# A change to a kernel

A Trainium2 kernel in Tile. Each change is traced through the code before it is run; then its result is given, and at the end why.

## The inputs

From the reference program:

~~~python
D_MODEL = 1024
BATCH = 1
SEQ = 256
DEPTH = 2
N_MIXERS = 2
A_CONFIGS = ((128, 1), (512, 4), (2048, 16))
A_GROUPS = len(A_CONFIGS)
A_HEADS = 16
A_HEAD_DIM = D_MODEL // A_HEADS
A_WIDTH = A_HEADS * A_HEAD_DIM
N_BUCKETS = 32
MAX_DISTANCE = 2048
B_HEADS = 4
B_DK = D_MODEL // 2 // B_HEADS
B_DV = D_MODEL // B_HEADS
B_QK = B_HEADS * B_DK
B_V = B_HEADS * B_DV
B_GATE_RANK = 16
B_TAU = 16.0
B_CHUNK = 64
B_IN = 2 * B_QK + B_V + B_GATE_RANK + B_V
D_FF = 2816
CONV_W = 3
EPS = 1e-6
NEG_INF = -1e30
N_A = (DEPTH + 1) // 2
N_B = DEPTH // 2
kernel_name = "hybrid_dilated_gla_convffn"
_drawn_inputs = setup_inputs
def setup_inputs(seed: int = 0) -> dict:
    key = jax.random.key(seed)
    ks = jax.random.split(key, 24)
    f32 = jnp.float32
    nrm = lambda k, shape, s: jax.random.normal(k, shape, f32) * s
    D = D_MODEL
    return {
        "x": nrm(ks[0], (BATCH, SEQ, D), 1.0),
        "c": nrm(ks[1], (BATCH, D), 1.0),
        "w_in_a": nrm(ks[2], (N_A, D, A_GROUPS * 3 * A_WIDTH), D ** -0.5),
        "w_out_a": nrm(ks[3], (N_A, A_WIDTH, D), A_WIDTH ** -0.5),
        "rel_bias": nrm(ks[4], (N_BUCKETS, A_GROUPS * A_HEADS), 0.5),
        "w_in_b": nrm(ks[5], (N_B, D, B_IN), D ** -0.5),
        "w_gate_b": nrm(ks[6], (N_B, B_GATE_RANK, B_QK), B_GATE_RANK ** -0.5),
        "b_gate_b": nrm(ks[7], (N_B, B_QK), 0.1),
        "gnorm_b": 1.0 + nrm(ks[8], (N_B, B_DV), 0.02),
        "w_out_b": nrm(ks[9], (N_B, B_V, D), B_V ** -0.5),
        "norm_mix": 1.0 + nrm(ks[10], (DEPTH, D), 0.02),
        "norm_ffn": 1.0 + nrm(ks[11], (DEPTH, D), 0.02),
        "w_ada": nrm(ks[12], (DEPTH, D, 6 * D), 0.5 * D ** -0.5),
        "b_ada": nrm(ks[13], (DEPTH, 6 * D), 0.02),
        "w_up": nrm(ks[14], (DEPTH, D, 2 * D_FF), D ** -0.5),
        "conv_w": nrm(ks[15], (DEPTH, CONV_W, 2 * D_FF), CONV_W ** -0.5),
        "conv_b": nrm(ks[16], (DEPTH, 2 * D_FF), 0.02),
        "w_down": nrm(ks[17], (DEPTH, D_FF, D), D_FF ** -0.5),
        "norm_final": 1.0 + nrm(ks[18], (D,), 0.02),
    }
def setup_inputs(seed=0):
    import zlib
    import numpy as np
    out = dict(_drawn_inputs(seed))
    spreads = {}
    factors = {'b_gate_b': 6.001,
     'gnorm_b': 8.0,
     'norm_mix': 6.756,
     'norm_ffn': 6.659,
     'conv_b': 6.834,
     'norm_final': 2.894}
    for name, (base, spread) in spreads.items():
        noise = np.random.default_rng([zlib.crc32(name.encode()), seed]).standard_normal(out[name].shape)
        drawn = base * np.exp(spread * noise) if base else spread * noise
        out[name] = __import__('jax').numpy.asarray(drawn.astype(out[name].dtype))
    for name, factor in factors.items():
        out[name] = (out[name] * factor).astype(out[name].dtype)
    return out
~~~

## The kernel

This version passes the check below.

~~~python
import math
from contextlib import ExitStack, contextmanager
import numpy as np
import concourse.bass as bass
import concourse.tile as tile
from concourse import mybir
from concourse.masks import make_identity
from concourse._compat import with_exitstack
F32 = mybir.dt.float32
EXP_LN = "natural_log_exp_and_others"
F32R = mybir.dt.float32r
U32 = mybir.dt.uint32
AF = mybir.ActivationFunctionType
ALU = mybir.AluOpType
P = 128
D = 1024
T = 256
KT = D // P
E = 64
NPAIR = 8
NG = 3
FF = 2816
NFF = FF // P
NH_B = 4
CH = 64
EPS = 1e-6
NEG = -1e30
CONFIGS = ((128, 1), (512, 4), (2048, 16))
N_BUCKETS = 32
MAX_DISTANCE = 2048
ROWS = ((0, 512), (2, 256), (1, 256))
NROW = 1024
BCOLS = 2 * P + T + 1
C_BADA = 0
C_NMIX = C_BADA + 96
C_NFFN = C_NMIX + 16
C_NFIN = C_NFFN + 16
C_CW = C_NFIN + 8
C_CB = C_CW + 2 * 3 * 44
C_BG = C_CB + 2 * 44
C_GN = C_BG + 4
C_END = C_GN + 2
ADA_ORDER = [x for kt in range(KT) for x in ((0, kt), (1, kt))]
ADA_ORDER += [(2, kt) for kt in range(KT)]
ADA_ORDER += [x for kt in range(KT) for x in ((3, kt), (4, kt))]
ADA_ORDER += [(5, kt) for kt in range(KT)]
@with_exitstack
def trunk(ctx: ExitStack, tc: tile.TileContext, I, out):
    nc = tc.nc
    PSUM = bass.MemoryType.PSUM
    const = ctx.enter_context(tc.tile_pool(name="const", bufs=1))
    state = ctx.enter_context(tc.tile_pool(name="state", bufs=1))
    wraw = ctx.enter_context(tc.tile_pool(name="wraw", bufs=4))
    wspl = ctx.enter_context(tc.tile_pool(name="wspl", bufs=3))
    tmp = ctx.enter_context(tc.tile_pool(name="tmp", bufs=3))
    psum = ctx.enter_context(tc.tile_pool(name="psum", bufs=2, space=PSUM))
    dram = ctx.enter_context(tc.tile_pool(name="dram", bufs=1, space=bass.MemoryType.DRAM))
    cycle = iter("pstpstst" * 1000)
    def bank(name="ps", tag=None):
        tag = tag or next(cycle)
        return psum.tile([P, 512], F32, tag=tag, name=name, bufs={"p": 2, "s": 3, "t": 3}[tag])
    mm = nc.tensor.matmul
    def exp_ln_after(last):
        with tc.issue_after(last.ins):
            nc.scalar.preload_act_table_set(EXP_LN)
    c_row = wspl.tile([P, 2048], F32, tag="whi", name="c_row")
    nc.sync.dma_start(c_row[:1, :D], I["c"])
    x_all = state.tile([P, KT, T], F32, name="x_all")
    x = [x_all[:, kt, :] for kt in range(KT)]
    for i in range(2):
        nc.sync.dma_start(x_all[:, 4 * i : 4 * i + 4, :], I["xT"][:, 4 * i : 4 * i + 4, :])
    small = const.tile([P, C_END], F32, name="small")
    nc.sync.dma_start(small, I["small"])
    def col(at):
        return small[:, at : at + 1]
    ones_row = const.tile([1, P], F32, name="ones_row")
    nc.vector.memset(ones_row, 1.0)
    ones_d = const.tile([P, P], F32, name="ones_d")
    nc.vector.memset(ones_d, 1.0 / D)
    ones_v = const.tile([P, P], F32, name="ones_v")
    nc.vector.memset(ones_v, 1.0 / 256)
    eps = const.tile([P, 1], F32, name="eps")
    nc.vector.memset(eps, EPS)
    ident = const.tile([P, P], F32, name="ident")
    make_identity(nc, ident)
    c_bc = const.tile([P, D], F32, name="c_bc")
    for n in range(2):
        ps = bank("cb", "t")
        mm(ps, ones_row, c_row[:1, 512 * n : 512 * n + 512], start=True, stop=True)
        silu = nc.scalar.activation(c_bc[:, 512 * n : 512 * n + 512], ps, AF.Silu)
    exp_ln_after(silu)
    mod = {}
    def ada_chunk(l, n, engines="vv"):
        raw = wraw.tile([P, 2048], F32, tag="raw", name="ada_raw")
        nc.sync.dma_start(raw, I["w_ada"][l, n])
        for s in range(2):
            piece, kt = ADA_ORDER[2 * n + s]
            dot = tmp.tile([P, 1], F32, tag="dot", name="dot", bufs=4)
            w = raw[:, D * s : D * s + D]
            if engines[s] == "v":
                nc.vector.tensor_tensor_reduce(
                    w, w, c_bc, op0=ALU.mult, op1=ALU.add, scale=1.0, scalar=0.0, accum_out=dot,
                )
            else:
                nc.gpsimd.tensor_tensor(w, w, c_bc, op=ALU.mult)
                nc.scalar.activation(w, w, AF.Identity, accum_out=dot)
            m = state.tile([P, 1], F32, tag=f"mod{l}{piece}{kt}", name="mod")
            b = col(C_BADA + 48 * l + 8 * piece + kt)
            if piece in (1, 4):
                g = col((C_NMIX if piece == 1 else C_NFFN) + 8 * l + kt)
                sc = tmp.tile([P, 1], F32, tag="sc", name="sc", bufs=4)
                nc.vector.tensor_scalar(sc, dot, b, 1.0, op0=ALU.add, op1=ALU.add)
                nc.vector.tensor_tensor(m, sc, g, op=ALU.mult)
            else:
                nc.vector.tensor_tensor(m, dot, b, op=ALU.add)
            mod[l, piece, kt] = m
    last_load = [None]
    def split(src, n, pool=True, dmas=1):
        raw = wraw.tile([P, 2048], F32, tag="raw", name="raw")
        for i in range(dmas):
            c = slice(n * i // dmas, n * (i + 1) // dmas)
            last_load[0] = nc.sync.dma_start(raw[:, c], src[:, c])
        hi = wspl.tile([P, 2048], F32R, tag="whi", name="whi")
        lo = wspl.tile([P, 2048], F32R, tag="wlo", name="wlo")
        for i in range(0, n, n // 2):
            c = slice(i, i + n // 2)
            nc.scalar.copy(hi[:, c], raw[:, c])
        cuts = [0, n // 2, n] if not pool else [0, 3 * n // 8, 3 * n // 4, n]
        for i, (a, b) in enumerate(zip(cuts, cuts[1:])):
            eng = nc.gpsimd if i == 2 else nc.vector
            eng.tensor_tensor(lo[:, a:b], raw[:, a:b], hi[:, a:b].bitcast(F32), op=ALU.subtract)
        return hi, lo
    def mm3(ps, a, b, start, stop):
        mm(ps, a[0], b[0], start=start, stop=False)
        mm(ps, a[0], b[1], start=False, stop=False)
        mm(ps, a[1], b[0], start=False, stop=stop)
    def hpart(name, dt, n=KT):
        return [state.tile([P, T], dt, tag=f"{name}{k}", name=name) for k in range(n)]
    def rstd_of(squares, ones, tag=None):
        ps = bank("ms", tag)
        for i, sq in enumerate(squares):
            mm(ps[:, :T], ones, sq, start=(i == 0), stop=(i == len(squares) - 1))
        ln = tmp.tile([P, T], F32, tag="ln", name="ln", bufs=2)
        nc.scalar.activation(ln, ps[:, :T], AF.Ln, bias=eps[:, 0:1])
        r = tmp.tile([P, T], F32, tag="rstd", name="rstd", bufs=2)
        nc.scalar.activation(r, ln, AF.Exp, scale=-0.5)
        return r
    sums = {}
    def add_square(kt):
        sq = tmp.tile([P, T], F32, tag="sq", name="sq")
        i = nc.scalar.activation(sq, x[kt], AF.Square)
        if kt in (0, KT - 1):
            sums[kt > 0] = sq
        else:
            acc = tmp.tile([P, T], F32, tag="sqacc", name="sqacc")
            (nc.gpsimd if kt < 6 else nc.vector).tensor_tensor(acc, sums[0], sq, op=ALU.add)
            sums[0] = acc
        if kt < 6:
            squared[0] = i
    h_hi, h_lo = hpart("hhi", F32R), hpart("hlo", F32R)
    def by_residue(ap):
        return ap.rearrange("p (i r) -> p r i", r=2)
    def in_order(ap):
        return ap.rearrange("p (r i) -> p i r", r=2)
    def grouped(ap):
        return ap.rearrange("p (r i) -> p r i", r=2)
    chain = {}
    squared = [None, None]
    @contextmanager
    def behind(*those):
        with ExitStack() as st:
            for i in those:
                st.enter_context(tc.issue_after(i.ins))
            yield
    def normed(l, sub, squares=None):
        r = rstd_of(squares or [sums[0], sums[1]], ones_d)
        for kt in range(KT):
            xr = tmp.tile([P, T], F32, tag="xr", name="xr")
            a, sh = mod[l, 3 * sub + 1, kt], mod[l, 3 * sub, kt]
            nc.vector.scalar_tensor_tensor(xr, x[kt], a[:, 0:1], r, op0=ALU.mult, op1=ALU.mult)
            src, hi, lo = xr[:, :], h_hi[kt][:, :], h_lo[kt][:, :]
            if (l, sub) == (0, 0):
                src, hi, lo = by_residue(src), grouped(hi), grouped(lo)
            i = nc.scalar.activation(hi, src, AF.Identity, bias=sh[:, 0:1])
            j = nc.vector.scalar_tensor_tensor(
                lo, src, sh[:, 0:1], hi.bitcast(F32), op0=ALU.add, op1=ALU.subtract
            )
            chain[kt] = i, j
        return [(h_hi[kt], h_lo[kt]) for kt in range(KT)]
    def residual(l, sub, kt, ps):
        g = mod[l, 3 * sub + 2, kt]
        i = nc.vector.scalar_tensor_tensor(x[kt], ps, g[:, 0:1], x[kt], op0=ALU.mult, op1=ALU.add)
        if kt < 6:
            squared[1] = i
    def parts(w, at, n=P):
        return w[0][:, at : at + n], w[1][:, at : at + n]
    tab = const.tile([33, 48], F32, name="tab")
    nc.sync.dma_start(tab[:32, :], I["rel_bias"])
    nc.vector.memset(tab[32:33, :], 1.0)
    oh = wspl.tile([P, 2048], F32, tag="whi", name="oh")
    nc.sync.dma_start(oh[:33, :NROW], I["onehot"])
    rows = wspl.tile([P, 2048], F32, tag="wlo", name="rows")
    rows_d = dram.tile([16, NROW], F32, name="rows_d")
    at_pool = tc.tile_pool(name="att", bufs=2)
    att = at_pool.__enter__()
    def load_bias(u):
        b = att.tile([P, 2, BCOLS], F32, tag="bias", name="bias")
        r = rows_d[:, :]
        for hh in range(2):
            at = r.offset + (2 * u + hh) * NROW
            src = bass.AP(r.tensor, at, [[2, P], [1, T + 1]])
            nc.sync.dma_start(b[:, hh, 2 * P :], src)
            src = bass.AP(r.tensor, at + 512, [[1, P], [256, 2], [1, P]])
            nc.sync.dma_start(b[:, hh, 0 : 2 * P].rearrange("p (g x) -> p g x", g=2), src)
        return b
    sq = att.tile([P, KT, T], F32, tag="bias", name="sq")
    nc.vector.tensor_tensor(sq[:, 0:4, :], x_all[:, 0:4, :], x_all[:, 0:4, :], op=ALU.mult)
    nc.scalar.activation(sq[:, 4:8, :], x_all[:, 4:8, :], AF.Square)
    for n in (4, 2, 1):
        nc.vector.tensor_tensor(sq[:, 0:n, :], sq[:, 0:n, :], sq[:, n : 2 * n, :], op=ALU.add)
    squares = [sq[:, 0, :]]
    at = 0
    for g, n in ROWS:
        ps = bank("rows", "s")
        c = slice(at, at + n)
        mm(ps[:16, :n], tab[:, 16 * g : 16 * g + 16], oh[:33, c], start=True, stop=True)
        nc.scalar.copy(rows[:16, c], ps[:16, :n])
        at += n
    w0 = []
    for kt in range(KT):
        ada_chunk(0, kt)
        w0.append(split(I["w0"][kt], 15 * P, dmas=2))
        if kt == 5:
            with tc.issue_after(last_load[0].ins):
                nc.sync.dma_start(rows_d, rows[:16, :NROW])
    h = normed(0, 0, squares=squares)
    o_hi, o_lo = [], []
    rest = [(0, n) for n in range(8, 24)] + [(1, n) for n in range(24)]
    def next_ada():
        if rest:
            ada_chunk(*rest.pop(0))
    def attend(u, q, k, v, bias):
        p_t = []
        for hh in range(2):
            e = slice(E * hh, E * hh + E)
            p = att.tile([P, 2, 512], F32, tag="prob", name="prob")
            m = tmp.tile([P, 8], F32, tag="m", name="m")
            b = bias[:, hh, :]
            for n in range(2):
                s = bank("s", "s")
                mm(s[:, 0:T], q[0][e, P * n : P * n + P], k[0][e, :], start=True, stop=True)
                for g in (1, 2):
                    c = slice(P * n, P * n + P)
                    mm(s[:, P * g + P : P * g + 2 * P], q[g][e, c], k[g][e, c], start=True, stop=True)
                first = BCOLS - 2 + n
                back = bass.AP(b.tensor, b.offset + first, [b.ap[0], [T - 1 - first, 2], [-1, T]])
                nc.vector.tensor_tensor_reduce(
                    p[:, n, :].rearrange("p (a b) -> p a b", a=2), s.rearrange("p (a b) -> p a b", a=2), back,
                    op0=ALU.add, op1=ALU.max, scale=1.0, scalar=-3e38, accum_out=m[:, n : n + 1],
                )
            nc.vector.tensor_scalar(m[:, 2:4], m[:, 0:2], -1.0, None, op0=ALU.mult)
            for n in range(2):
                nc.scalar.activation(p[:, n, :], p[:, n, :], AF.Exp, bias=m[:, 2 + n : 3 + n],
                                     accum_out=m[:, 4 + n : 5 + n])
            nc.vector.reciprocal(m[:, 6:8], m[:, 4:6])
            dg = att.tile([P, 2, P], F32, tag="dg", name="dg")
            for n in range(2):
                nc.vector.tensor_scalar(dg[:, n, :], ident, m[:, 6 + n : 7 + n], None, op0=ALU.mult)
            pt = att.tile([P, 2, 512], F32, tag="pt", name="pt")
            for n in range(2):
                t = bank("t", "t")
                for j in range(2):
                    keys = by_residue(p[:, j, 0:T])[:, n, :]
                    mm(t[:, P * j : P * j + P], keys, dg[:, j, :], start=True, stop=True)
                for g in (1, 2):
                    mm(t[:, P * g + P : P * g + 2 * P], p[:, n, P * g + P : P * g + 2 * P], dg[:, n, :],
                       start=True, stop=True)
                (nc.vector.tensor_copy if n else nc.scalar.copy)(pt[:, n, :], t)
            p_t.append(pt)
        po = bank("po", "t")
        for n in range(2):
            for hh in range(2):
                mm(po[E * hh : E * hh + E, :T], v[n][:, E * hh : E * hh + E], p_t[hh][:, n, 0:T],
                   start=(n == 0), stop=False)
        for n in range(2):
            for g in (1, 2):
                for hh in range(2):
                    mm(po[E * hh : E * hh + E, P * n : P * n + P],
                       v[n][:, P * g + E * hh : P * g + E * hh + E],
                       p_t[hh][:, n, P * g + P : P * g + 2 * P], start=False, stop=(n == 1 and g == 2))
        hi = att.tile([P, T], F32R, tag=f"ohi{u}", name="ohi", bufs=1)
        lo = att.tile([P, T], F32R, tag=f"olo{u}", name="olo", bufs=1)
        src, hv, lv = in_order(po[:, :T]), *(z.rearrange("p (i r) -> p i r", r=2) for z in (hi, lo))
        nc.scalar.copy(hv, src)
        nc.vector.tensor_tensor(lv, src, hv.bitcast(F32), op=ALU.subtract)
        o_hi.append(hi)
        o_lo.append(lo)
    def evacuate(q, k, g, pq, pk):
        nc.scalar.mul(q[g], pq, 0.125)
        if g == 0:
            nc.vector.tensor_copy(k[g].rearrange("p (i r) -> p i r", r=2), in_order(pk))
        else:
            nc.vector.tensor_copy(k[g], pk)
    for u in range(NPAIR):
        with tc.issue_after(last_load[0].ins):
            bias = load_bias(u)
        q = [att.tile([P, T], F32, tag=f"q{g}", name="q") for g in range(NG)]
        k = [att.tile([P, T], F32, tag=f"k{g}", name="k") for g in range(NG)]
        v = [att.tile([P, NG * P], F32, tag=f"v{t}", name="v") for t in range(2)]
        if u == 0:
            b0 = [bank("pqk", tg) for tg in "ssspp"]
            pqk = [b[:, T * i : T * i + T] for b in b0[:3] for i in range(2)]
            pv = b0[3:]
            b1 = [bank("pqk", "t") for _ in range(3)]
            pqk1 = [b[:, T * i : T * i + T] for b in b1 for i in range(2)]
            for kt in range(KT):
                s, e = kt == 0, kt == KT - 1
                for i in range(2 * NG):
                    mm3(pqk[i][:, :T], parts(w0[kt], P * i), h[kt], s and i % 2 == 0, e and i % 2 == 1)
                wv = parts(w0[kt], 6 * P, NG * P)
                for t in range(2):
                    ht = [y[:, P * t : P * t + P] for y in h[kt]]
                    mm3(pv[t][:, : NG * P], ht, wv, s, e)
                for i in range(2 * NG):
                    mm3(pqk1[i], parts(w0[kt], 9 * P + P * i), h[kt], s and i % 2 == 0, e and i % 2 == 1)
        if u < 2:
            for g in range(NG):
                evacuate(q, k, g, (pqk, pqk1)[u][2 * g], (pqk, pqk1)[u][2 * g + 1])
        else:
            for g in range(NG):
                w = split(I["wqk"][u - 2, g], 2048)
                pqk = bank("pqk", "p")
                pq, pk = pqk[:, :T], pqk[:, T:]
                for kt in range(KT):
                    s, e = kt == 0, kt == KT - 1
                    mm3(pq[:, :T], parts(w, 2 * P * kt), h[kt], s, False)
                    mm3(pk[:, :T], parts(w, 2 * P * kt + P), h[kt], False, e)
                evacuate(q, k, g, pq, pk)
        if u > 0:
            pv = [bank("pv", "p") for _ in range(2)]
            for half in range(2):
                w = split(I["wv"][u - 1, half], 1536)
                for k4 in range(4):
                    kt = 4 * half + k4
                    wv = parts(w, 384 * k4, 384)
                    for t in range(2):
                        ht = [y[:, P * t : P * t + P] for y in h[kt]]
                        mm3(pv[t][:, :384], ht, wv, kt == 0, kt == KT - 1)
        nc.scalar.copy(v[0], pv[0][:, :384])
        nc.vector.tensor_copy(v[1], pv[1][:, :384])
        attend(u, q, k, v, bias)
        if 0 < u < NPAIR - 1:
            for n in range(3):
                next_ada()
    o = list(zip(o_hi, o_lo))
    def project(src, o, l, sub):
        for n in range(4):
            w = split(src[n], 2048)
            ps = [bank("py", "ppst"[n])] * 2
            if n == 3:
                ps[1] = bank("py", "s")
            order = [(kt, i) for kt in range(KT) for i in range(2)]
            if n == 3:
                order.sort(key=lambda x: x[1])
            for kt, i in order:
                mm3(ps[i][:, T * i : T * i + T], parts(w, 2 * P * kt + P * i), o[kt],
                    kt == 0 and (n == 3 or i == 0), kt == KT - 1 and (n == 3 or i == 1))
            for i in range(2):
                residual(l, sub, 2 * n + i, ps[i][:, T * i : T * i + T])
                add_square(2 * n + i)
    project(I["w_out_a"], o, 0, 0)
    at_pool.__exit__(None, None, None)
    def ffn(l):
        h = normed(l, 1)
        with tc.tile_pool(name=f"ffn{l}", bufs=2) as pool:
            g_hi = [pool.tile([P, T], F32R, tag=f"ghi{i}", name="ghi", bufs=1) for i in range(NFF)]
            g_lo = [pool.tile([P, T], F32R, tag=f"glo{i}", name="glo", bufs=1) for i in range(NFF)]
            for i in range(NFF):
                with behind(*((), chain[3], chain[7])[min(i, 2)]):
                    w = split(I["w_up"][l, i], 2048)
                pab = bank("pab")
                pu = [pab[:, :T], pab[:, T:]]
                for kt in range(KT):
                    for s in range(2):
                        mm3(pu[s][:, :T], parts(w, 2 * P * kt + P * s), h[kt], kt == 0 and s == 0, kt == KT - 1 and s == 1)
                ab = []
                for s in range(2):
                    f = i + NFF * s
                    cw = [col(C_CW + 132 * l + 44 * j + f) for j in range(3)]
                    r = pool.tile([P, T], F32, tag=f"r{s}", name="r")
                    u = pu[s]
                    nc.scalar.activation(r, u[:, :T], AF.Identity, scale=cw[2], bias=col(C_CB + 44 * l + f))
                    nc.vector.scalar_tensor_tensor(r[:, 1:T], u[:, 0 : T - 1], cw[1], r[:, 1:T],
                                                   op0=ALU.mult, op1=ALU.add)
                    nc.vector.scalar_tensor_tensor(r[:, 2:T], u[:, 0 : T - 2], cw[0], r[:, 2:T],
                                                   op0=ALU.mult, op1=ALU.add)
                    ab.append(r)
                sa = pool.tile([P, T], F32, tag="sa", name="sa")
                silu = nc.scalar.activation(sa, ab[0], AF.Silu)
                g32 = pool.tile([P, T], F32, tag="g32", name="g32")
                nc.vector.tensor_tensor(g32, sa, ab[1], op=ALU.mult)
                nc.scalar.copy(g_hi[i], g32)
                nc.vector.tensor_tensor(g_lo[i], g32, g_hi[i].bitcast(F32), op=ALU.subtract)
                if i % (3, 5)[l] == 2 and i < 20:
                    with behind(*chain[7]):
                        next_ada()
            exp_ln_after(silu)
            for f2 in range(0, KT, 2):
                pd = [bank("pd") for _ in range(2)]
                for half, f in ((0, 0), (0, 1), (1, 0), (1, 1)):
                    w = split(I["w_down"][l, f2 + f, half], 11 * P)
                    for j in range(11):
                        i = 11 * half + j
                        mm3(pd[f][:, :T], parts(w, P * j), (g_hi[i], g_lo[i]), i == 0, i == NFF - 1)
                for f in range(2):
                    residual(l, 1, f2 + f, pd[f][:, :T])
                    add_square(f2 + f)
                    if l == 0 and f2 < 6:
                        next_ada()
    ffn(0)
    gl_pool = tc.tile_pool(name="gla", bufs=1)
    gla = gl_pool.__enter__()
    def gt(shape, name, dt=F32, bufs=1, tag=None):
        return gla.tile(shape, dt, tag=tag or name, name=name, bufs=bufs)
    nbg = gt([P, NH_B], "nbg")
    nc.vector.tensor_scalar(nbg, small[:, C_BG : C_BG + 4], -1.0, None, op0=ALU.mult)
    keep = gt([P, NH_B * T], "keep", tag="D")
    nc.gpsimd.memset(keep, 1.0)
    nc.gpsimd.memset(keep.rearrange("p (n c) -> p n c", c=CH)[:, :, 0:1], 0.0)
    h = normed(1, 0)
    causal = gt([P, P], "causal")
    nc.sync.dma_start(causal, I["causal"])
    with behind(*squared):
        w_gl = split(I["w_glr"], 7 * 16 + P)
    w_g = gt([16, 512], "w_g")
    nc.sync.dma_start(w_g, I["w_gate"])
    ps = bank("glr")
    for kt in range(KT):
        mm3(ps[:, :T], parts(w_gl, 16 * kt), h[kt], kt == 0, kt == KT - 1)
    glr = gt([16, T], "glr")
    glr_copy = nc.vector.tensor_copy(glr, ps[:16, :T])
    nz = gt([P, NH_B * T], "nz", tag="A")
    for hd in range(NH_B):
        ps = bank("z")
        mm(ps[:, :T], w_g[:, P * hd : P * hd + P], glr, start=True, stop=True)
        nc.scalar.activation(nz[:, T * hd : T * hd + T], ps[:, :T], AF.Identity,
                             scale=-1.0, bias=nbg[:, hd : hd + 1])
    ea = gt([P, NH_B * T], "ea", tag="B")
    nc.scalar.activation(ea, nz, AF.Abs)
    nc.scalar.activation(ea, ea, AF.Exp, scale=-1.0)
    nc.scalar.activation(ea, ea, AF.Ln, bias=1.0)
    sp = gt([P, NH_B * T], "sp", tag="C")
    nc.vector.scalar_tensor_tensor(sp, nz, 0.0, ea, op0=ALU.max, op1=ALU.add)
    cs = gt([P, NH_B * T], "cs")
    nc.vector.tensor_tensor_scan(cs, keep, sp, 0.0, op0=ALU.mult, op1=ALU.add)
    cs3 = cs.rearrange("p (n c) -> p n c", c=CH)
    last = cs3[:, :, CH - 1 : CH]
    e_q, e_k, e_d = (gt([P, NH_B * T], n, tag=t) for n, t in (("e_q", "A"), ("e_k", "B"), ("e_d", "D")))
    nc.scalar.activation(e_q, cs, AF.Exp, scale=-1.0 / 16)
    nc.scalar.activation(e_k, cs, AF.Exp, scale=1.0 / 16)
    dl = gt([P, NH_B * T], "dl", tag="C")
    nc.vector.tensor_tensor(dl.rearrange("p (n c) -> p n c", c=CH), cs3,
                            last.to_broadcast([P, NH_B * 4, CH]), op=ALU.subtract)
    nc.scalar.activation(e_d, dl, AF.Exp, scale=1.0 / 16)
    dec = gt([P, NH_B * 4], "dec")
    nc.scalar.activation(dec, last.rearrange("p n c -> p (n c)"), AF.Exp, scale=-1.0 / 16)
    pv = [[bank("pv", tg) for _ in range(2)] for tg in "ps"]
    for n in range(4):
        with behind(*((chain[7][0], glr_copy) if n else squared)):
            w = split(I["w_v_b"][n], 2048)
            if n:
                next_ada()
        for i in range(2):
            kt = 2 * n + i
            for t in range(2):
                ht = [y[:, P * t : P * t + P] for y in h[kt]]
                for s in range(2):
                    mm3(pv[t][s], ht, parts(w, D * i + 512 * s, 512), kt == 0, kt == KT - 1)
    v = [gt([P, D], f"v{t}") for t in range(2)]
    for t in range(2):
        nc.scalar.copy(v[t][:, 0:512], pv[t][0])
        nc.vector.tensor_copy(v[t][:, 512:D], pv[t][1])
    s_r = []
    for n in range(4):
        w = split(I["w_r_b"][n], 2048)
        pr = bank("pr")
        for kt in range(KT):
            for s in range(2):
                mm3(pr[:, T * s : T * s + T], parts(w, 2 * P * kt + P * s), h[kt],
                    kt == 0 and s == 0, kt == KT - 1 and s == 1)
        r = gt([P, 2, T], f"sr{n}")
        next_ada()
        silu = nc.scalar.activation(r, pr.rearrange("p (a b) -> p a b", a=2), AF.Silu)
        for et in range(2):
            nc.gpsimd.tensor_scalar(r[:, et, :], r[:, et, :], col(C_GN + et), None, op0=ALU.mult)
        s_r.append(r)
    exp_ln_after(silu)
    o = []
    for hd in range(NH_B):
        w = split(I["w_qk_b"][hd], 2048)
        pqk = bank("pqk", "p")
        pq, pk = pqk[:, :T], pqk[:, T:]
        for kt in range(KT):
            mm3(pq, parts(w, 2 * P * kt), h[kt], kt == 0, False)
            mm3(pk, parts(w, 2 * P * kt + P), h[kt], False, kt == KT - 1)
        c = slice(T * hd, T * hd + T)
        q_t, k_t, k_d = (gt([P, T], nm, bufs=2) for nm in ("q_t", "k_t", "k_d"))
        nc.vector.scalar_tensor_tensor(q_t, pq, P ** -0.5, e_q[:, c], op0=ALU.mult, op1=ALU.mult)
        nc.vector.tensor_tensor(k_t, pk, e_k[:, c], op=ALU.mult)
        nc.vector.tensor_tensor(k_d, pk, e_d[:, c], op=ALU.mult)
        a_t = []
        ps = bank("a", "s")
        for t in range(2):
            c = slice(P * t, P * t + P)
            mm(ps[:, c], k_t[:, c], q_t[:, c], start=True, stop=True)
            a = gt([P, P], f"a{t}", bufs=2)
            nc.gpsimd.memset(a, 0.0)
            nc.vector.copy_predicated(a, causal.bitcast(U32), ps[:, c])
            a_t.append(a)
        ps = bank("kdt", "t")
        kd = gt([P, T], "kdT", bufs=2)
        for t in range(2):
            c = slice(P * t, P * t + P)
            nc.tensor.transpose(ps[:, c], k_d[:, c], ident)
        nc.vector.tensor_copy(kd, ps[:, :T])
        vh = slice(T * hd, T * hd + T)
        st = []
        for n in range(3):
            t, r = n // 2, slice(CH * (n % 2), CH * (n % 2) + CH)
            ps = bank("kv", "stt"[n])
            mm(ps[:, :T], kd[r, P * t : P * t + P], v[t][r, vh], start=True, stop=True)
            s = gt([P, T], f"st{n}")
            if n == 0:
                nc.vector.tensor_copy(s, ps[:, :T])
            else:
                nc.vector.scalar_tensor_tensor(s, st[-1], dec[:, 4 * hd + n : 4 * hd + n + 1], ps[:, :T],
                                               op0=ALU.mult, op1=ALU.add)
            st.append(s)
        po = bank("o", "s")
        for et in range(2):
            ev = slice(T * hd + P * et, T * hd + P * et + P)
            for t in range(2):
                d = po[:, T * et + P * t : T * et + P * t + P]
                mm(d, v[t][:, ev], a_t[t], start=True, stop=False)
                for n in range(2 * t, 2 * t + 2):
                    if n:
                        mm(po[:, T * et + CH * n : T * et + CH * n + CH],
                           st[n - 1][:, P * et : P * et + P], q_t[:, CH * n : CH * n + CH],
                           start=False, stop=(n % 2 == 1))
        sq = gt([P, 2 * T], "osq", bufs=2)
        nc.scalar.activation(sq, po, AF.Square)
        acc = gt([P, T], "oacc", bufs=2)
        nc.vector.tensor_tensor(acc, sq[:, 0:T], sq[:, T : 2 * T], op=ALU.add)
        og = gt([P, 2, T], "og", bufs=2)
        nc.vector.tensor_tensor(og, po.rearrange("p (a b) -> p a b", a=2), s_r[hd], op=ALU.mult)
        rr = rstd_of([acc], ones_v, "t")
        for et in range(2):
            i = 2 * hd + et
            on = og[:, et, :]
            nc.vector.tensor_tensor(on, on, rr, op=ALU.mult)
            hi, lo = gt([P, T], f"ohi{i}", F32R), gt([P, T], f"olo{i}", F32R)
            nc.scalar.copy(hi, on)
            nc.vector.tensor_tensor(lo, on, hi.bitcast(F32), op=ALU.subtract)
            o.append((hi, lo))
    project(I["w_out_b"], o, 1, 0)
    gl_pool.__exit__(None, None, None)
    ffn(1)
    with tc.tile_pool(name="fin", bufs=1) as pool:
        y = pool.tile([P, KT, T], F32, name="y")
        xg = pool.tile([P, KT - 1, T], F32, name="xg")
        for kt in range(KT - 1):
            nc.gpsimd.tensor_scalar(xg[:, kt, :], x[kt], col(C_NFIN + kt), None, op0=ALU.mult)
        r = rstd_of([sums[0], sums[1]], ones_d)
        for kt in range(3):
            nc.gpsimd.tensor_tensor(y[:, kt, :], xg[:, kt, :], r, op=ALU.mult)
        for kt in range(3, KT - 1):
            nc.vector.tensor_tensor(y[:, kt, :], xg[:, kt, :], r, op=ALU.mult)
        nc.vector.scalar_tensor_tensor(y[:, 7, :], x[7], col(C_NFIN + 7), r, op0=ALU.mult, op1=ALU.mult)
        for eng, a, b in ((nc.sync, 3, 6), (nc.scalar, 0, 3), (nc.sync, 6, 8)):
            eng.dma_start(out[a:b].rearrange("k p t -> p k t"), y[:, a:b, :])
def _bias_onehot():
    oh = np.zeros((33, NROW), np.float32)
    exact = N_BUCKETS // 2
    at = 0
    for g, size in ROWS:
        window, dilation = CONFIGS[g]
        dist = np.arange(512) - 255 if g == 0 else 2 * (np.arange(256) - 127)
        n = np.maximum(dist, exact).astype(np.float32)
        large = exact + (
            np.log(n / np.float32(exact)) / np.float32(math.log(MAX_DISTANCE / exact)) * np.float32(N_BUCKETS - exact)
        ).astype(np.int32)
        bucket = np.where(dist < exact, dist, np.minimum(large, N_BUCKETS - 1))
        ok = (dist >= 0) & (dist <= window) & (dist % dilation == 0) & (dist < T)
        for j in range(size):
            oh[bucket[j] if ok[j] else 32, at + j] = 1.0 if ok[j] else NEG
        at += size
    return oh
def _laid_out(a):
    A = {}
    def vec(v):
        return v.reshape(-1, P).T
    A["c"] = a["c"]
    A["small"] = np.concatenate(
        [vec(a[n]) for n in ("b_ada", "norm_mix", "norm_ffn", "norm_final", "conv_w", "conv_b", "b_gate_b", "gnorm_b")],
        axis=1,
    )
    A["xT"] = a["x"][0].T.reshape(KT, P, T).transpose(1, 0, 2)
    wa = a["w_ada"].reshape(2, D, 6, KT, P)
    wa = np.stack([wa[:, :, p, k, :] for p, k in ADA_ORDER], axis=1)
    A["w_ada"] = wa.reshape(2, 24, 2, D, P).transpose(0, 1, 4, 2, 3).reshape(2, 24, P, 2 * D)
    A["rel_bias"] = a["rel_bias"]
    A["onehot"] = _bias_onehot()
    w = a["w_in_a"][0].reshape(KT, P, NG, 3, NPAIR, P)
    qk = w[:, :, :, 0:2]
    A["w0"] = np.concatenate(
        [
            qk[:, :, :, :, 0].reshape(KT, P, 6 * P),
            w[:, :, :, 2, 0].reshape(KT, P, 3 * P),
            qk[:, :, :, :, 1].reshape(KT, P, 6 * P),
        ],
        axis=2,
    )
    A["wqk"] = qk[:, :, :, :, 2:].transpose(4, 2, 1, 0, 3, 5).reshape(6, NG, P, 2048)
    A["wv"] = w[:, :, :, 2, 1:].reshape(2, 4, P, NG, 7, P).transpose(4, 0, 2, 1, 3, 5).reshape(7, 2, P, 1536)
    def pairs(w):
        n = w.shape[1] // 256
        return w.reshape(KT, P, n, 256).transpose(2, 1, 0, 3).reshape(n, P, 2048)
    A["w_out_a"] = pairs(a["w_out_a"][0])
    A["w_out_b"] = pairs(a["w_out_b"][0])
    wu = a["w_up"].reshape(2, KT, P, 2, NFF, P)
    A["w_up"] = wu.transpose(0, 4, 2, 1, 3, 5).reshape(2, NFF, P, 2048)
    wd = a["w_down"].reshape(2, 2, 11, P, KT, P)
    A["w_down"] = wd.transpose(0, 4, 1, 3, 2, 5).reshape(2, KT, 2, P, 11 * P)
    wb = a["w_in_b"][0]
    A["w_qk_b"] = wb[:, 0:1024].reshape(KT, P, 2, NH_B, P).transpose(3, 1, 0, 2, 4).reshape(NH_B, P, 2048)
    A["w_v_b"] = wb[:, 1024:2048].reshape(4, 2, P, D).transpose(0, 2, 1, 3).reshape(4, P, 2 * D)
    A["w_glr"] = wb[:, 2048:2064].reshape(KT, P, 16).transpose(1, 0, 2).reshape(P, KT * 16)
    A["w_glr"] = np.pad(A["w_glr"], ((0, 0), (0, P - 16)))
    A["w_r_b"] = pairs(wb[:, 2064:])
    A["w_gate"] = a["w_gate_b"][0]
    s, t = np.arange(P)[:, None], np.arange(P)[None, :]
    A["causal"] = ((s // CH == t // CH) & (s <= t)).astype(np.float32)
    return {k: np.ascontiguousarray(v) for k, v in A.items()}
def build(arrays):
    import concourse.bacc as bacc
    nc = bacc.Bacc("TRN2", target_bir_lowering=False, num_devices=1)
    I = {
        k: nc.dram_tensor(f"in_{k}", v.shape, mybir.dt.from_np(v.dtype), kind="ExternalInput").ap()
        for k, v in arrays.items()
    }
    out = nc.dram_tensor("out_y", (KT, P, T), F32, kind="ExternalOutput").ap()
    with tile.TileContext(nc, schedule_with_timeline_sim=True) as tc:
        trunk(tc, I, out)
    return nc
def kernel(**inputs):
    from concourse.bass_utils import run_bass_kernel_spmd
    arrays = _laid_out({k: np.asarray(v) for k, v in inputs.items()})
    nc = build(arrays)
    r = run_bass_kernel_spmd(nc, [{f"in_{k}": v for k, v in arrays.items()}], core_ids=[0])
    y = r.results[0]["out_y"]
    return np.ascontiguousarray(y.reshape(D, T).T.reshape(1, T, D))
~~~

## The check

Each version is built for the chip and then run in the instruction-level simulator with its race detector on. The run must end, and the outputs must be finite and agree with the reference within bounds. A version can fail by a data race, a semaphore race, a deadlock, NaN or inf, wrong values, a read of memory that it has not written, or a refusal by the build. The simulator fills memory that was never written with NaN and refuses most reads of bytes that still belong to an earlier tile. Tile gives a tile its slot at its first write; tiles of one tag take their slots in the order in which the code first writes them, while other ready work may be reordered; a deadlock over slots is found when the kernel is built.

## Change 1, to the kernel above

~~~diff
--- before.py
+++ after.py
@@ -136,14 +136,15 @@
         mm(ps, a[1], b[0], start=False, stop=stop)
     def hpart(name, dt, n=KT):
         return [state.tile([P, T], dt, tag=f"{name}{k}", name=name) for k in range(n)]
+    norm_ops = []
     def rstd_of(squares, ones, tag=None):
         ps = bank("ms", tag)
         for i, sq in enumerate(squares):
-            mm(ps[:, :T], ones, sq, start=(i == 0), stop=(i == len(squares) - 1))
+            a = mm(ps[:, :T], ones, sq, start=(i == 0), stop=(i == len(squares) - 1))
         ln = tmp.tile([P, T], F32, tag="ln", name="ln", bufs=2)
         nc.scalar.activation(ln, ps[:, :T], AF.Ln, bias=eps[:, 0:1])
         r = tmp.tile([P, T], F32, tag="rstd", name="rstd", bufs=2)
-        nc.scalar.activation(r, ln, AF.Exp, scale=-0.5)
+        norm_ops[:] = a, nc.scalar.activation(r, ln, AF.Exp, scale=-0.5)
         return r
     sums = {}
     def add_square(kt):
@@ -199,10 +200,10 @@
     nc.vector.memset(tab[32:33, :], 1.0)
     oh = wspl.tile([P, 2048], F32, tag="whi", name="oh")
     nc.sync.dma_start(oh[:33, :NROW], I["onehot"])
-    rows = wspl.tile([P, 2048], F32, tag="wlo", name="rows")
     rows_d = dram.tile([16, NROW], F32, name="rows_d")
     at_pool = tc.tile_pool(name="att", bufs=2)
     att = at_pool.__enter__()
+    rows = att.tile([16, NROW], F32, tag="prob", name="rows")
     def load_bias(u):
         b = att.tile([P, 2, BCOLS], F32, tag="bias", name="bias")
         r = rows_d[:, :]
@@ -219,21 +220,21 @@
     for n in (4, 2, 1):
         nc.vector.tensor_tensor(sq[:, 0:n, :], sq[:, 0:n, :], sq[:, n : 2 * n, :], op=ALU.add)
     squares = [sq[:, 0, :]]
-    at = 0
-    for g, n in ROWS:
-        ps = bank("rows", "s")
-        c = slice(at, at + n)
-        mm(ps[:16, :n], tab[:, 16 * g : 16 * g + 16], oh[:33, c], start=True, stop=True)
-        nc.scalar.copy(rows[:16, c], ps[:16, :n])
-        at += n
     w0 = []
     for kt in range(KT):
         ada_chunk(0, kt)
-        w0.append(split(I["w0"][kt], 15 * P, dmas=2))
-        if kt == 5:
-            with tc.issue_after(last_load[0].ins):
-                nc.sync.dma_start(rows_d, rows[:16, :NROW])
+        w0.append(split(I["w0"][kt], 15 * P, dmas=1 if kt else 2))
     h = normed(0, 0, squares=squares)
+    with behind(*norm_ops):
+        at = 0
+        for g, n in ROWS:
+            ps = bank("rows", "s")
+            c = slice(at, at + n)
+            mm(ps[:16, :n], tab[:, 16 * g : 16 * g + 16], oh[:33, c], start=True, stop=True)
+            nc.scalar.copy(rows[:, c], ps[:16, :n])
+            at += n
+    with tc.issue_after(last_load[0].ins):
+        nc.sync.dma_start(rows_d, rows)
     o_hi, o_lo = [], []
     rest = [(0, n) for n in range(8, 24)] + [(1, n) for n in range(24)]
     def next_ada():
@@ -415,6 +416,8 @@
                 for f in range(2):
                     residual(l, 1, f2 + f, pd[f][:, :T])
                     add_square(f2 + f)
+                    if l == 1 and f2 + f < KT - 1:
+                        nc.scalar.mul(x[f2 + f], x[f2 + f], col(C_NFIN + f2 + f))
                     if l == 0 and f2 < 6:
                         next_ada()
     ffn(0)
@@ -565,19 +568,14 @@
     project(I["w_out_b"], o, 1, 0)
     gl_pool.__exit__(None, None, None)
     ffn(1)
-    with tc.tile_pool(name="fin", bufs=1) as pool:
-        y = pool.tile([P, KT, T], F32, name="y")
-        xg = pool.tile([P, KT - 1, T], F32, name="xg")
-        for kt in range(KT - 1):
-            nc.gpsimd.tensor_scalar(xg[:, kt, :], x[kt], col(C_NFIN + kt), None, op0=ALU.mult)
-        r = rstd_of([sums[0], sums[1]], ones_d)
-        for kt in range(3):
-            nc.gpsimd.tensor_tensor(y[:, kt, :], xg[:, kt, :], r, op=ALU.mult)
-        for kt in range(3, KT - 1):
-            nc.vector.tensor_tensor(y[:, kt, :], xg[:, kt, :], r, op=ALU.mult)
-        nc.vector.scalar_tensor_tensor(y[:, 7, :], x[7], col(C_NFIN + 7), r, op0=ALU.mult, op1=ALU.mult)
-        for eng, a, b in ((nc.sync, 3, 6), (nc.scalar, 0, 3), (nc.sync, 6, 8)):
-            eng.dma_start(out[a:b].rearrange("k p t -> p k t"), y[:, a:b, :])
+    r = rstd_of([sums[0], sums[1]], ones_d)
+    for kt in range(2):
+        nc.gpsimd.tensor_tensor(x[kt], x[kt], r, op=ALU.mult)
+    for kt in range(2, KT - 1):
+        nc.vector.tensor_tensor(x[kt], x[kt], r, op=ALU.mult)
+    nc.vector.scalar_tensor_tensor(x[7], x[7], col(C_NFIN + 7), r, op0=ALU.mult, op1=ALU.mult)
+    for eng, a, b in ((nc.sync, 2, 5), (nc.scalar, 0, 2), (nc.sync, 5, 8)):
+        eng.dma_start(out[a:b].rearrange("k p t -> p k t"), x_all[:, a:b, :])
 def _bias_onehot():
     oh = np.zeros((33, NROW), np.float32)
     exact = N_BUCKETS // 2
~~~

### Trace

1. The hunks in order.
- `rstd_of` names its last matmul `a` and stores `a` and the Exp in `norm_ops`.
- `rows` leaves `wspl` tag "wlo" ([P, 2048]) for `att` tag "prob" as [16, 1024].
- The three rows matmuls and copies (PSUM tag "s", tiles `tab`, `oh`) move below `normed(0, 0)`, under `behind(*norm_ops)`. The `rows_d` write moves from kt 5 to after them. The w0 loads for kt > 0 use one DMA.
- `ffn(1)` scales `x[0..6]` in place by `C_NFIN` after each square.
- The end loses pool "fin", multiplies `x` in place and stores from `x_all` in slices 2:5, 0:2 and 5:8.

2. `norm_ops[:] = a, nc.scalar.activation(...)` assigns a two-element tuple into a list. `a` is bound because `squares` has at least one entry. At the only use, the latest call is `normed(0, 0, squares=squares)`, so `a` is the TensorE matmul on `sq[:, 0, :]` and the other is the ScalarE Exp. `behind` takes `.ins` of each, as it does for `chain` and `squared`. The edges bind only instructions of the same engine: rows matmuls after `a`, rows copies after the Exp. `behind` is defined above the use.

3. Do those edges close a cycle? The Exp needs the Ln, which needs bank "ms" (first `next(cycle)`, "p") and `sq`. `sq` needs only `x_all`. Neither `a` nor the Exp needs a w0 split, a mod tile or a rows result. The edges run forward only.

4. The "whi" slots (3) are the riskiest count, since `oh` now lives longer. First writes run `c_row`, `oh`, hi0, hi1, ..., hi7. `c_row` is read by the two "cb" matmuls and then freed. hi0 takes the third slot and hi1 takes `c_row`'s. hi2 waits for `oh` or hi0. Is either release blocked by hi2?
- `oh` ends at the third rows matmul, which needs `tab`, a bank "s" and `a`.
- hi0 ends at the kt = 0 matmuls, which need `h[0]`, hence `mod[0, 0, 0]` and `mod[0, 1, 0]`. `ADA_ORDER` puts both in chunk 0, loaded before w0[0].

Neither waits for hi2.

Middle trip: hi5 needs a slot freed by kt 2 or an earlier one, and kt 2 needs chunk 2 and lo2. Last trip: hi7 needs kt 4 done at worst, which needs chunk 4. All raw loads (4 slots, order ada0, w0[0], ada1, w0[1], ...) precede their successors. "wlo" loses a tenant, so lo0, lo1 and lo2 fit at once. No cycle here.

5. PSUM. Tag "s" has 3 banks: rows g 0, 2, 1 come first, then the three `pqk` banks of u = 0. Each rows bank ends at its ScalarE copy, which waits on the Exp only. The kt = 0 matmuls of u = 0 may wait for them, and nothing in the rows work waits for those matmuls. Tag "p" (2): "ms" is read by Ln, then the two `pv` banks follow; the second `pv` needs "ms" freed, which Ln does. Tag "t" (3): two "cb" banks end at Silu, then three `pqk1` banks. The explicit "s" tag does not consume `cycle`, so later tags are unchanged. Each rows matmul is at most 512 fp32, one bank, with `start=True`.

6. `rows` in tag "prob". A slot is sized by `p`: 2 * 512 * 4 = 4096 bytes; `rows` is 1024 * 4 = 4096 bytes, so nothing grows. Its first write, in copy g = 0, precedes any `p` in the code. The copies cover columns 0:512, 512:768 and 768:1024 of partitions 0 to 15, the whole tile, so the DMA reads only written bytes. For u = 0 the first `p` takes the other slot; the second waits for the `rows_d` DMA. That DMA needs the copies and must follow w0[7]'s load in issue order. Does w0[7]'s load depend on `attend(0)`? It needs a raw slot, freed by splits up to w0[5], freed through the kt 2 and kt 3 projections into s, p and t banks. None of these involves `p`. Closed.

7. DRAM order. `rows_d` is written whole, then `load_bias(0)` reads it through `bass.AP(r.tensor, ...)`. Both are behind the same `last_load`, because no split stands between them. The write and read now stand close together, so could a read pass the write? The Trainium skill says DMAs on one queue do not order each other's data, so the completion wait must be there. `rows_d` is a tile of a Tile pool, its accesses are recorded on that tensor, and the write precedes the reads in code. The wait comes from that record and not from the distance that kt 5 gave. Reads for u = 0 reach at most offset 1 * 1024 + 2 * 127 + 256 = 1534, and the highest row is 15, in bounds. `bias` tag (2): `sq` is one slot and is freed after `a`; bias 0 and 1 then fit.

8. Does `dmas=1 if kt else 2` leave columns unread? With dmas=1, `c` is 0:1920, the whole width. Each half of `hi` then depends on one DMA. Values are unchanged.

9. `nc.scalar.mul(x[f], x[f], col(...))` runs after `residual` and `add_square(f)`. The Square reads `x[f]` before the in-place write on the same engine, and Tile orders the WAR. The multiplier is a [P, 1] SBUF operand; the Trainium skill says ACTIVATE's scale may be a per-partition pointer, so it is legal. Does anything read the unscaled `x` afterward? In `ffn(1)`, `normed(1, 1)` is finished with `x[kt]` before `residual` writes it, and each kt has one residual. `f2 + f < 7` skips x[7]. `l == 1` leaves the first ffn alone. `project` for layer 1 calls `add_square` without the scale. `sums` hold separate tiles `sq` and `sqacc`, with squares of unscaled x, as the mean needs.

10. The end. `x[0]`, `x[1]` on GpSimd and `x[2..6]` on VectorE become x * nfin * r, and x[7] gets nfin and r at once. The product is the old `xg * r` with the same factors. GpSimd operands are all SBUF. Output equals input exactly in each, elementwise at the same address, so the in-place form holds. The stores cover kt 2-4, 0-1 and 5-7: all eight once, after the multiplies of their slices. `r` is a `tmp` tile last read by these multiplies. `x_all` lives in `state`, open to the end, so dropping "fin" leaves no dangling read and only lowers the space.

11. Leftovers: `at` and `c` in the moved loop are plain locals; `load_bias` has its own `at`. `tab` has 32 DMA rows and a memset row 32, all written. The rows copies on ScalarE use Copy, which every table set holds, so the Ln/Exp set is undisturbed.

12. Weighing. No cycle over slots was found in whi, wlo, raw, prob, bias or the PSUM tags, and the algebra of the final norm is kept. The riskiest access is the `rows_d` write just ahead of the `load_bias` reads, closed by both going through the `rows_d` tile in code order; next is `oh` held longer, closed by `a` needing only `sq`. The forecast is a pass.

Verdict before the run: it passes the check (chance of passing: 90 in 100).

### Result

The version passed the check.

## Why change 1 passed

A near version deadlocked:

~~~text
DeadlockException: Deadlock detected!
Tile pqk_365 (needed by I-373, InstMatmult from kernel.py::134) is waiting for a slot of tag 's' of pool 'psum' (bufs=3); all of that tag's slots are held by rows_342, rows_345, rows_348.
Tile whi_213 (needed by I-215, InstTensorCopy from kernel.py::127) is waiting for a slot of tag 'whi' (without tag= or offset=, a tile's tag is its name) of pool 'wspl' (bufs=3); all of that tag's slots are held by whi_150, whi_171, whi_192.
Tile ada_raw_283 (needed by I-284, InstDMACopy from kernel.py::95) is waiting for a slot of tag 'raw' of pool 'wraw' (bufs=4); all of that tag's slots are held by raw_211, raw_232, raw_253, raw_274.
[cut]
~~~

From that version to this one:

~~~diff
--- before.py
+++ after.py
@@ -201,8 +201,8 @@
     oh = wspl.tile([P, 2048], F32, tag="whi", name="oh")
     nc.sync.dma_start(oh[:33, :NROW], I["onehot"])
-    rows = wspl.tile([P, 2048], F32, tag="wlo", name="rows")
     rows_d = dram.tile([16, NROW], F32, name="rows_d")
     at_pool = tc.tile_pool(name="att", bufs=2)
     att = at_pool.__enter__()
+    rows = att.tile([16, NROW], F32, tag="prob", name="rows")
     def load_bias(u):
         b = att.tile([P, 2, BCOLS], F32, tag="bias", name="bias")
@@ -232,8 +232,8 @@
             c = slice(at, at + n)
             mm(ps[:16, :n], tab[:, 16 * g : 16 * g + 16], oh[:33, c], start=True, stop=True)
-            nc.scalar.copy(rows[:16, c], ps[:16, :n])
+            nc.scalar.copy(rows[:, c], ps[:16, :n])
             at += n
     with tc.issue_after(last_load[0].ins):
-        nc.sync.dma_start(rows_d, rows[:16, :NROW])
+        nc.sync.dma_start(rows_d, rows)
     o_hi, o_lo = [], []
     rest = [(0, n) for n in range(8, 24)] + [(1, n) for n in range(24)]
~~~

The fragile place is the first write of `rows`, now made by `nc.scalar.copy(rows[:, c], ps[:16, :n])` after all eight w0 splits. The deciding rule is in the check's text: a tile takes its slot at its first write, and tiles of one tag are first written in code order.

`rows = att.tile([16, NROW], F32, tag="prob", name="rows")` keeps it right. `rows` is the first tenant of "prob", so its slot is free. The copies run once the matmuls and the Exp are done, the three "s" banks are released, and `pqk` can start.

In the near version `rows` had tag "wlo". Its first write then stood behind those of all eight `lo` tiles, in three slots. The message shows the ring: `rows_342`, `rows_345` and `rows_348` hold every "s" bank, and `pqk_365` waits for one. Without the projections, `whi_150`, `whi_171` and `whi_192` are not released, so `whi_213` waits and `ada_raw_283` waits behind full raw slots. The printed message names no "wlo" wait; from the code, the link back to `rows` is its first write, which stands behind those of the `lo` tiles.

The original kernel also had `rows` in "wlo", but wrote it before the first split, which protected it. The near version got no program, so nothing of it reaches a chip. This version on a chip: not run.

The trace in hindsight. The forecast was right. Step 6 decided it: the first write of `rows` precedes any `p` and finds a free "prob" slot. Step 4 noted only that "wlo" loses a tenant, and no step said that `rows` there would close a ring.

False steps:
- Step 5, "which waits on the Exp only": each copy also needs its matmul, and the first needs a slot for `rows`, the very wait that deadlocked the near version.
- Step 6, "freed by splits up to w0[5], freed through the kt 2 and kt 3 projections": the ada tiles leave "raw" without any split, so once w0[3]'s slot is free, chunk 7 and then w0[7] can use it. That needs hi3 and lo3, hence the kt 0 projections only. Even w0[5]'s slot would need hi5 and lo5, hence kt 0 to 2 and not kt 3.
- Step 7, "at most offset 1 * 1024 + 2 * 127 + 256 = 1534": the second source reaches 1024 + 512 + 127 + 256 + 127 = 2046, still inside row 1.

The pass settles the slot doubt at the build, and the `rows_d` ordering doubt in the simulator only.

To carry over. When the code that first writes a tile is moved below other tiles of its tag, redo the slot order from first writes, and check whether freeing those earlier tiles needs a PSUM bank that the moved code itself holds.
